# A change to a kernel

A Trainium2 kernel in raw Bass. Each change is traced through the code before it is run; then its result is given, and at the end why.

## The inputs

From the reference program:

~~~python
D_MODEL = 1024
BATCH = 1
SEQ = 256
DEPTH = 2
D_MIX = D_MODEL
CONV_CH = D_MIX // 2
SGU_CH = D_MIX - CONV_CH
CONV_GROUPS = 8
SGU_HEADS = 4
SGU_HEAD_DIM = SGU_CH // SGU_HEADS
CONV_WIDTH = 31
CHUNK = 128
D_IN = 2 * CONV_CH + 2 * SGU_CH
D_FF = 2816
N_EXPERTS = 8
TOP_K = 2
N_DENSE = (DEPTH + 1) // 2
N_MOE = DEPTH // 2
EPS = 1e-6
DEPTH_2 = 1
N_META = 16
BLOCK = 128
PAD = BLOCK - N_META
HEAD_DIM = 64
SB_HEADS = 8
SB_WIDTH = SB_HEADS * HEAD_DIM
SWA_Q_HEADS = 16
SWA_KV_HEADS = 2
SWA_GROUP = SWA_Q_HEADS // SWA_KV_HEADS
SWA_WIDTH = SWA_Q_HEADS * HEAD_DIM
SWA_KV_WIDTH = SWA_KV_HEADS * HEAD_DIM
WINDOW = 128
ROPE_THETA = 10000.0
RMS_EPS = 1e-6
SPLITS = (SB_WIDTH, SB_WIDTH, SB_WIDTH, SWA_WIDTH, SWA_KV_WIDTH, SWA_KV_WIDTH, SB_WIDTH, SWA_WIDTH, D_MODEL, D_MODEL)
IN_COLS = sum(SPLITS)
_drawn_inputs = setup_inputs
def setup_inputs(seed=0):
    out = dict(first_inputs(seed))
    for name, value in second_inputs(seed + 1).items():
        if name != "x":
            out[name + "_2"] = value
    return out
def setup_inputs(seed=0):
    import zlib
    import numpy as np
    out = dict(_drawn_inputs(seed))
    spreads = {}
    factors = {'conv_nb': 3.478,
     'sgu_nb': 3.863,
     'norm_gain_2': 7.977,
     'attn_sinks_2': 8.0,
     'final_norm_gain_2': 2.707}
    for name, (base, spread) in spreads.items():
        noise = np.random.default_rng([zlib.crc32(name.encode()), seed]).standard_normal(out[name].shape)
        drawn = base * np.exp(spread * noise) if base else spread * noise
        out[name] = __import__('jax').numpy.asarray(drawn.astype(out[name].dtype))
    for name, factor in factors.items():
        out[name] = (out[name] * factor).astype(out[name].dtype)
    return out
~~~

## The kernel

This version passes the check below. Parts that the changes do not touch are left out, as marked.

~~~python
import numpy as np
import concourse.bass as bass
from concourse import mybir
F32 = mybir.dt.float32
F32R = mybir.dt.float32r
BF16 = mybir.dt.bfloat16
I32 = mybir.dt.int32
ALU = mybir.AluOpType
ACT = mybir.ActivationFunctionType
AX = mybir.AxisListType
P = 128
T = 256
NB = T // P
D = 1024
KT = D // P
CC = 512
CT = CC // P
ZC = 4 * CC
TAPS = 31
# ... lines 20 to 22 left out
NE = 8
EPS = 1e-6
ITEMS = NE + (2 * T) // (P + 1)
NEG = -1e30
RAWS, SPLITS = 4, 3
RAWSB = 3
SLOT = 3072
MIX_CHUNKS = 12
FFN_CHUNKS = 24
TW = 352
HALF = FF // 2
HT = FT // 2
PIECES = ((0, 512), (512, 1024), (1024, HALF))
LAYER_CHUNKS = MIX_CHUNKS + FFN_CHUNKS
MOE0 = LAYER_CHUNKS + MIX_CHUNKS
SLOTB = 2048
BCH_IN, BCH_SB, BCH_SW, BCH_OUT = 25, 2, 4, 4
META = 16
HD = 64
# ... lines 42 to 48 left out
W2 = 512
TM = T + META
def constants():
    i = np.arange(P)
    ident = np.eye(P)
# ... lines 54 to 65 left out
    before = (i[:, None] < i[None, :]).astype(float)
    e = np.arange(NE)
    earlier = np.tile((e[None, :] < e[:, None]).astype(float).reshape(1, -1), (P, 1))
# ... lines 69 to 75 left out
    half = HD // 2
# ... lines 77 to 89 left out
def model_program(nc, a, out):
# ... lines 91 to 112 left out
    xT_hi, xT_lo = xTm_hi[:, :, 0:T], xTm_lo[:, :, 0:T]
    gain = place("gain", [P, D], F32)
    small = place("small", [P, 2 * P], F32)
    ident, iota = small[:, 0:P], small[:, P:2 * P]
    eps = place("eps", [P, 1], F32)
    sumsq = place("sumsq", [P, NB], F32)
    std = place("std", [P, NB], F32)
# ... lines 120 to 129 left out
    xn = nc.alloc_sbuf_tensor_at("xn", [P, NB, D], F32, offset=R0)
# ... lines 131 to 143 left out
    cols = place("cols", [P, 16 + CT * TAPS], F32, cur)
# ... lines 145 to 189 left out
    before, ones = croute[:, 0:P], croute[:, P:2 * P]
    earlier = croute[:, 2 * P:2 * P + NE * NE].rearrange("p (a b) -> p a b", a=NE)
# ... lines 192 to 209 left out
    which = place("which", [P, 3, NE], F32, cur)
# ... lines 211 to 246 left out
    rden = place("rden", [P, 8, 4], F32, cur)
# ... lines 248 to 257 left out
    ps = nc.alloc_psum_tensor("ps", [P, 8, 512], F32)
# ... lines 259 to 262 left out
    def sem(name):
        return nc.alloc_semaphore(name)
    w_landed = [sem(f"w_landed{s}") for s in range(RAWS)]
    hi_made, lo_made, w_used = sem("hi_made"), sem("lo_made"), sem("w_used")
    wb_landed = [sem(f"wb_landed{s}") for s in range(RAWSB)]
    bhi_made, blo_made, bw_used = sem("bhi_made"), sem("blo_made"), sem("bw_used")
# ... lines 269 to 275 left out
    std_made, rstd_made, xn_made = sem("std_made"), sem("rstd_made"), sem("xn_made")
    xt_filled, xt_hi, xt_lo = sem("xt_filled"), sem("xt_hi"), sem("xt_lo")
    acc_ready, x_made = sem("acc_ready"), sem("x_made")
# ... lines 279 to 294 left out
    ht_filled, ht_hi, ht_lo = sem("ht_filled"), sem("ht_hi"), sem("ht_lo")
    router_hi_made, router_lo_made = sem("router_hi_made"), sem("router_lo_made")
    logits_ready, logit_made, expo_made = sem("logits_ready"), sem("logit_made"), sem("expo_made")
    chosen_made, places_ready, routed = sem("chosen_made"), sem("places_ready"), sem("routed")
    xs_hi, xs_lo = sem("xs_hi"), sem("xs_lo")
    pick_made, rows_made = sem("pick_made"), sem("rows_made")
    g0_filled, g0_hi, g0_freed = sem("g0_filled"), sem("g0_hi"), sem("g0_freed")
# ... lines 302 to 308 stand in the diff
    SOLO_TILE, PE_TILE = 2, 3
    PAIR_STEPS = len(PAIR) * TAPS
    CONV_STEPS = PAIR_STEPS + TAPS + 1
    TILE_FILLS = 6
    GN_BANKS = ((2, 3), (4, 5))
    HC = CC // 2
    GATHER_BANKS = (4, 5, 6, 7)
# ... lines 316 to 321 left out
    def words(c):
        if c >= MOE0:
            j = (c - MOE0) % FFN_CHUNKS
            return 2 * HALF if j < 16 else D * len(half_tiles(j - 16))
# ... lines 326 to 328 left out
        return 8 * TW if j < 16 else D * len(down_tiles(j - 16))
# ... lines 330 to 356 left out
    def chunk(i, j):
        return MOE0 + FFN_CHUNKS * i + j
# ... lines 359 to 365 left out
    def load_item(sp, i, j, src):
        sp.wait_ge(lo_made, chunk(i, j - RAWS + 1))
        rows, width = src.shape[1], src.shape[2]
        sp.dma_start(slot_view(raw, j % RAWS, rows, width), src).then_inc(w_landed[j % RAWS], 16)
    def make_high(act, c):
        act.wait_ge(w_landed[c % RAWS], 16 * (c // RAWS + 1))
        if c >= SPLITS:
            act.wait_ge(w_used, c - SPLITS + 1)
        n = words(c)
        nc.scalar.activation(high[:, c % SPLITS, 0:n], raw[:, c % RAWS, 0:n], ACT.Copy).then_inc(hi_made, 1)
    def make_high_item(act, i, j):
        act.wait_ge(w_landed[j % RAWS], 16 * (MOE0 // RAWS + j // RAWS + 1) + i * (16 * FFN_CHUNKS // RAWS))
        act.wait_ge(w_used, chunk(i, j - SPLITS + 1))
# ... lines 379 to 385 left out
    def make_low_item(dve, i, j):
        dve.wait_ge(hi_made, chunk(i, j + 1))
# ... lines 388 to 390 left out
    def keep_warm(bank, count):
        for _ in range(count):
            nc.tensor.transpose(ps[:, bank, 0:P], ident, ident)
    def three(out, xh, xl, wh, wl, first, last):
        nc.tensor.matmul(out, xh, wh, start=first, stop=False)
        nc.tensor.matmul(out, xh, wl, start=False, stop=False)
        return nc.tensor.matmul(out, xl, wh, start=False, stop=last)
    def row_product(hT, lT, tiles, s, acc_of, blocks, first, last, rings=None, done=None):
        hr, lr = rings or (high, low)
        wh, wl = (slot_view(r, s, len(tiles), D) for r in (hr, lr))
# ... lines 401 to 421 left out
    X_AFTER = {20: (0, 1), 21: (1, 0)}
# ... lines 423 to 432 left out
    mv_filled, mv_read, half_filled, tile_read = sem("mv_filled"), sem("mv_read"), sem("half_filled"), sem("tile_read")
# ... lines 434 to 443 left out
    y_ready, merged_made, x2_made, out_written = sem("y_ready"), sem("merged_made"), sem("x2_made"), sem("out_written")
    upto, minus_ones = csec[:, 0:P], csec[:, P:2 * P]
    CHUNKS2 = BCH_IN + BCH_SB + BCH_SW + BCH_OUT
    def angle(n, which):
        first = 2 * P + 2 * HD * n + HD * which
        return csec[:, first:first + HD]
    V, KV, Q0, Q1, ZB, Z0, Z1, B0, B1, G0, G1 = range(11)
    TILE_CHUNKS = ((0, 1), (6,), (7, 8), (9, 10), (11, 12), (13, 14), (15, 16), (17, 18), (19, 20), (21, 22), (23, 24))
    COLUMN = {0: O_SBV, 2: O_SBK, 4: O_SBQ, 6: O_SWK, 7: O_SWQ, 9: O_SWQ + W2, 11: O_SBZ, 13: O_SWZ, 15: O_SWZ + W2,
              17: O_GSB, 19: O_GSB + W2, 21: O_GSW, 23: O_GSW + W2}
    FILL = (4, 5)
    EXPS = 5
    K_BANKS, Q_BANKS = (0, 1, 2, 3), (4, 5, 6, 7)
    SB_BANK, SB_META = (0, 6), (2, 3)
    PT_BANK, PV_BANK = 6, 7
    SB_OUT = (6, 7, 2, 3)
    SW_OUT = (0, 1, 4, 5)
    def tile_of(c):
        return next(n for n, cs in enumerate(TILE_CHUNKS) if c in cs)
    def input_source(c):
# ... lines 464 to 466 left out
        rows = slice(0, 4 * P) if c == first else slice(4 * P, 8 * P)
        return a["w_in_2"][0, rows, COLUMN[first]:COLUMN[first] + W2].rearrange("(t p) n -> p t n", p=P)
# ... lines 469 to 477 left out
    def second_loads(sp, n_items):
        sp.wait_ge(w_used, chunk(n_items, 0) - 4)
        sp.dma_start(gain_b[:, :], a["norm_gain_2"][0:1, :].to_broadcast([P, D])).then_inc(gain_b_landed, 16)
        for c in range(CHUNKS2):
            if c < 2:
                sp.wait_ge(lo_made, chunk(n_items, 0) - 3 + c)
            elif c >= RAWSB:
                sp.wait_ge(blo_made, c - RAWSB + 1)
            src = input_source(c) if c < BCH_IN else branch_source(c)
            sp.dma_start(slot_view(rawb, c % RAWSB, src.shape[1], src.shape[2]), src).then_inc(wb_landed[c % RAWSB], 16)
        for b in range(NB):
            sp.wait_ge(xn_made, 2 * NORMS - 1 + b)
            sp.dma_start(out[0, b * P:b * P + P, :], xn[:, b, :]).then_inc(out_written, 16)
        sp.wait_ge(out_written, 32)
    def second_small_loads(pool):
# ... lines 493 to 500 left out
        pool.tensor_copy(identb[:, :], ident).then_inc(masks_made, 1)
# ... lines 502 to 509 left out
    def second_scalar(act, n_items, prepare, norm_std, xt_high, finish):
        steps = [0]
        def step(ins):
            steps[0] += 1
            ins.then_inc(act_steps, 1)
            act.wait_ge(act_steps, steps[0])
        def high2(c):
            if c < 2:
                act.wait_ge(lo_made, chunk(n_items, 0) - 1 + c)
            act.wait_ge(wb_landed[c % RAWSB], 16 * (c // RAWSB + 1))
            if c >= SPLITS:
                act.wait_ge(bw_used, c - SPLITS + 1)
            nc.scalar.activation(highb[:, c % SPLITS, :], rawb[:, c % RAWSB, :], ACT.Copy).then_inc(bhi_made, 1)
        def read(n, b, func=ACT.Copy):
# ... lines 524 to 528 left out
            if b == 0 and n != KV:
                act.wait_ge(half_filled, n + 1 - (n > KV))
            else:
                act.wait_ge(bw_used, TILE_CHUNKS[n][-1] + 1)
            nc.scalar.activation(target, ps[:, FILL[b], 0:width], func).then_inc(tile_read, 1)
        def key_tile(t):
            if t < 3:
                act.wait_ge(col_filled, t + 1)
            else:
                act.wait_ge(bw_used, 4)
            nc.scalar.activation(sbkT[:, t, :], ps[:, K_BANKS[t], 0:TM], ACT.Copy).then_inc(kt_made, 1)
        def query_tile(t):
            if t < 3:
                act.wait_ge(col_filled, 3 + t + 1)
            else:
                act.wait_ge(bw_used, 6)
            nc.scalar.activation(sbqT[:, t, :], ps[:, Q_BANKS[t], 0:T], ACT.Copy, scale=HD ** -0.5).then_inc(qt_made, 1)
        def sb_log(p):
# ... lines 547 to 552 left out
            nc.scalar.activation(sb_x[:, u, :, :], sb_x[:, u, :, :], ACT.Ln, bias=one[:, 0:1]).then_inc(sb_log_made, 1)
            nc.scalar.activation(sb_xm[:, u, :], sb_xm[:, u, :], ACT.Ln, bias=one[0:META, 0:1]).then_inc(sb_log_made, 1)
# ... lines 555 to 559 left out
        def query_fill(n):
            act.wait_ge(qk_filled, n + 2)
            nc.scalar.activation(swqT[:, 2 * n:2 * n + 2, :], ps[:, 2 - n % 2, :].rearrange("p (t n) -> p t n", t=2), ACT.Copy,
                                 scale=HD ** -0.5).then_inc(qk_act, 1)
        def sw_exp(h):
# ... lines 565 to 569 left out
            for n in range(4):
                nc.scalar.activation(prob[:, u, n, :], ps[:, s + n % 2, n // 2 * T:n // 2 * T + T], ACT.Exp,
                                     bias=nmax[:, u, n:n + 1], accum_out=den[:, u, n:n + 1]).then_inc(prob_made, 1)
# ... lines 573 to 590 left out
        finish(n_items, last=True)
        high2(2)
        prepare(ACT.Sqrt)
        act.wait_ge(moe_added, 2)
        norm_std(4, 0)
        norm_std(4, 1)
        act.wait_ge(xn_made, 9)
        norm_std(5, 0)
        norm_std(5, 1)
        nc.scalar.preload_act_table_set("natural_log_exp_and_others")
        xt_high(4, 0)
        xt_high(4, 1)
        high2(3)
        read(V, 0)
        high2(4)
        read(V, 1)
        high2(5)
        key_tile(0)
        key_tile(1)
        key_tile(2)
        high2(6)
        key_tile(3)
# ... lines 613 to 620 left out
        nc.scalar.activation(meta_v[:, SBW:], ps[0:META, FILL[0], 2 * KVW:4 * KVW], ACT.Copy).then_inc(mv_read, 1)
# ... lines 622 to 673 left out
        nc.scalar.activation(gsig[:, 1, :, 0:W2], gsig[:, 1, :, 0:W2], ACT.Sigmoid).then_inc(gsig_made, 1)
# ... lines 675 to 677 left out
        for c in range(27, 32):
            high2(c)
        high2(32)
        xt_high(5, 0, SB_OUT)
        high2(33)
        xt_high(5, 1, SB_OUT)
        high2(34)
# ... lines 685 to 691 stand in the diff
                dve.wait_ge(w_used, chunk(n_items, 0) - 2 + c)
            dve.wait_ge(bhi_made, c + 1)
            nc.vector.tensor_tensor(lowb[:, c % SPLITS, :], rawb[:, c % RAWSB, :], f(highb[:, c % SPLITS, :]),
                                    ALU.subtract).then_inc(blo_made, 1)
        def rotate(rows, src, heads, n):
            half = HD // 2
            v3 = src.rearrange("p (h d) -> p h d", h=heads)
# ... lines 699 to 717 left out
        def rope_queries(n):
            dve.wait_ge(tile_read, 2 * n + 2)
            for b in range(NB):
                rotate(P, qkv[:, b, W2 * (n - Q0):W2 * (n - Q0) + W2], SWH // 2, b).then_inc(rope_q, 1)
# ... lines 722 to 750 left out
        def sw_den(h):
# ... lines 752 to 754 left out
            nc.vector.reciprocal(rden[:, h, :], rden[:, h, :]).then_inc(den_made, 1)
# ... lines 756 to 760 left out
        def sw_read(h):
# ... lines 762 to 766 left out
            nc.vector.tensor_tensor(qkv[:, b, first:first + 4 * HD].rearrange("p (h d) -> p h d", h=4),
                                    ps[:, PV_BANK, u * 4 * HD:(u + 1) * 4 * HD].rearrange("p (h d) -> p h d", h=4),
                                    rden[:, h, :].rearrange("p (h o) -> p h o", o=1).to_broadcast([P, 4, HD]),
# ... lines 770 to 784 left out
        low2(0)
        low2(1)
        add_last_item()
        nc.vector.memset(one[:, :], 1.0).then_inc(region_free, 1)
        dve.wait_ge(moe_added, 4)
        norm_sum(4)
        norm_apply(4, x, 0)
        norm_apply(4, x, 1)
        dve.wait_ge(xn_made, 10)
# ... lines 794 to 802 stand in the diff
            low2(c)
        sb_m(0)
        rope_keys()
        low2(9)
        sb_m(1)
        low2(10)
        rope_queries(Q0)
        sb_read(0)
        low2(11)
        sb_m(2)
        sb_read(1)
        low2(12)
        rope_queries(Q1)
        low2(13)
        sb_m(3)
        sb_read(2)
        low2(14)
        low2(15)
# ... lines 821 to 823 left out
        low2(16)
        query_fill(3)
        sw_max(0)
        low2(17)
# ... lines 828 to 831 left out
        low2(18)
# ... lines 833 to 835 left out
        low2(19)
        for h in range(1, 6):
# ... lines 838 to 841 left out
            low2(19 + h)
# ... lines 843 to 849 left out
        low2(25)
        sw_read(7)
        sw_gate(1)
        sb_low()
        low2(26)
        sw_low(1)
        low2(27)
        for b in range(NB):
            for half in range(2):
                c = slice(half * 512, half * 512 + 512)
# ... lines 860 to 866 stand in the diff
            g2 = gsig[:, 1, b, c]
            if b == 0:
                dve.wait_ge(y_ready, 1)
            else:
                dve.wait_ge(bw_used, BCH_IN + BCH_SB + BCH_SW)
            dve.wait_ge(gsig_made, 2)
            dve.wait_ge(tile_read, 22)
            step(nc.vector.tensor_tensor(g2, ps[:, SW_OUT[2 * b + half], :], g2, ALU.mult))
# ... lines 875 to 882 stand in the diff
        low2(34)
        def add_last(b):
            for half in range(2):
                part = x[:, b, half * 512:half * 512 + 512]
# ... lines 887 to 899 stand in the diff
        def wide(c, rows=4, width=W2):
            return tuple(slot_view(r, c % SPLITS, rows, width) for r in (highb, lowb))
        def meta_values(c, bank, first, rows, width):
            pe.wait_ge(blo_made, c + 1)
            wh, wl = wide(c, rows, width)
            for k in range(rows):
                kt = 4 * (c % 2) + k if rows == 4 else k
                mm = three(ps[0:META, bank, first:first + width], xTm_hi[:, kt, T:TM], xTm_lo[:, kt, T:TM], wh[:, k, :], wl[:, k, :],
                           kt == 0, kt == KT - 1)
            return mm
        def block(c, b, rows=4, width=W2):
            wh, wl = wide(c, rows, width)
            second_half = c == TILE_CHUNKS[tile_of(c)][-1]
            for k in range(rows):
                kt = 4 * second_half + k if rows == 4 else k
                mm = three(ps[:, FILL[b], 0:width], xT_hi[:, kt, b * P:b * P + P], xT_lo[:, kt, b * P:b * P + P],
                           wh[:, k, :], wl[:, k, :], kt == 0, kt == KT - 1)
            return mm
        def fill(c):
            n = tile_of(c)
            first, last = c == TILE_CHUNKS[n][0], c == TILE_CHUNKS[n][-1]
            pe.wait_ge(blo_made, c + 1)
            for b in range(NB):
                if first:
                    pe.wait_ge(tile_read, 2 * (n - 1) + b + 1)
                    if n == Q0 and b == 0:
                        pe.wait_ge(mv_read, 2)
                mm = block(c, b)
                if last and b == 0:
                    mm.then_inc(half_filled, 1)
            mm.then_inc(bw_used, 1)
        def values():
            for c in range(2):
# ... lines 933 to 946 stand in the diff
            for t in range(4):
                if not c % 2 and banks[t] in FILL:
                    pe.wait_ge(tile_read, FILL.index(banks[t]) + 1)
                for k in range(4):
                    kt = 4 * (c % 2) + k
                    o, cols = ps[:, banks[t], 0:width], slice(t * P, t * P + P)
                    nc.tensor.matmul(o, wh[:, k, cols], xTm_hi[:, kt, 0:width], start=kt == 0, stop=False)
                    nc.tensor.matmul(o, wh[:, k, cols], xTm_lo[:, kt, 0:width], start=False, stop=False)
                    mm = nc.tensor.matmul(o, wl[:, k, cols], xTm_hi[:, kt, 0:width], start=False, stop=kt == KT - 1)
                if c % 2 and t < 3:
                    mm.then_inc(col_filled, 1)
            mm.then_inc(bw_used, 1)
        def keys_values():
            c = TILE_CHUNKS[KV][0]
            pe.wait_ge(blo_made, c + 1)
            pe.wait_ge(qt_made, 1)
            block(c, 0, KT, 2 * KVW)
            meta_values(c, FILL[0], 2 * KVW, KT, 2 * KVW).then_inc(mv_filled, 1)
            pe.wait_ge(qt_made, 2)
            block(c, 1, KT, 2 * KVW).then_inc(bw_used, 1)
# ... lines 967 to 1108 left out
        def branch_block(c, b, tiles, hT, lT, banks, first, last):
            wh, wl = wide(c, 2, D)
            for n, t in enumerate(tiles):
                for half in range(2):
                    cols = slice(half * 512, half * 512 + 512)
                    mm = three(ps[:, banks[2 * b + half], :], hT[:, t, b * P:b * P + P], lT[:, t, b * P:b * P + P],
                               wh[:, n, cols], wl[:, n, cols], first and n == 0, last and n == len(tiles) - 1)
            return mm
        last_item()
        meta_values(0, 3, 0, 4, W2)
        meta_values(1, 3, 0, 4, W2).then_inc(mv_filled, 1)
# ... lines 1120 to 1169 left out
        for n in range(BCH_SB):
            c = BCH_IN + n
            pe.wait_ge(blo_made, c + 1)
            for b in range(NB):
                mm = branch_block(c, b, (2 * n, 2 * n + 1), sbT_hi, sbT_lo, SB_OUT, n == 0, n == BCH_SB - 1)
            mm.then_inc(bw_used, 1)
        pe.wait_ge(ot_lo, 6)
        pe.wait_ge(tile_read, 22)
        for n in range(BCH_SW):
            c = BCH_IN + BCH_SB + n
            pe.wait_ge(blo_made, c + 1)
            for b in range(NB):
                mm = branch_block(c, b, (2 * n, 2 * n + 1), osT_hi, osT_lo, SW_OUT, n == 0, n == BCH_SW - 1)
                if b == 0 and n == BCH_SW - 1:
                    mm.then_inc(y_ready, 1)
            mm.then_inc(bw_used, 1)
        def merged_transposes(b):
            pe.wait_ge(merged_made, 4 + 2 * b + 2)
            for m in range(2):
                for kk in range(4):
# ... lines 1190 to 1211 stand in the diff
    def dense_transposes(pe, j):
        for m in DENSE_AFTER.get(j, ()):
            pe.wait_ge(mult_made, 2 * (-(-(2 * m + 2) * P // TW)))
            if m >= 2:
                pe.wait_ge(ht_lo, m - 1)
            for kk in range(2):
                t = (2 * m + kk) % (4 * TW // P)
                for b in range(NB):
                    mm = nc.tensor.transpose(ps[:, TP[m % 2], (2 * kk + b) * P:(2 * kk + b + 1) * P],
                                             h[:, b, t * P:t * P + P], ident)
            mm.then_inc(ht_filled, 1)
    with nc.Block() as block:
        @block.sync
        def _(sp):
            for b in range(NB):
                sp.dma_start(x[:, b, :], a["x"][0, b * P:b * P + P, :]).then_inc(x_landed[b], 16)
            sp.dma_start(gain[:, :], a["norm_mix"][0:1, :].to_broadcast([P, D])).then_inc(gain_landed[0], 16)
            sp.dma_start(small[:, :], a["c_small"]).then_inc(small_landed, 16)
            c = 0
            for l in range(2):
# ... lines 1232 to 1234 left out
                if l == 0:
                    for j in range(FFN_CHUNKS):
                        load(sp, c, ffn_source(j))
                        c += 1
                        if 4 <= j < 16:
                            zero = a["c_zero"][0:1, :].to_broadcast([P, D])
# ... lines 1241 to 1261 left out
            n_items = sp.value_load(plan[0:1, 3:4], min_val=NE - 1, max_val=ITEMS - 1) + 1
# ... lines 1263 to 1271 left out
        def _(pool):
            def load_gain(n, src):
                pool.wait_ge(xn_made, 2 * n)
                pool.dma_start(gain[:, :], src.to_broadcast([P, D])).then_inc(gain_landed[1], 16)
# ... lines 1276 to 1308 left out
            for r in range(2):
                for b in range(NB):
                    pool.indirect_dma_start(xs, bass.IndirectOffsetOnAxis(row_idx[:, r, b:b + 1], 0), xn[:, b, :],
                                            None).then_inc(xs_landed, 16)
            pool.wait_ge(routed, 1)
            n_items = pool.value_load(plan[0:1, 3:4], min_val=NE - 1, max_val=ITEMS - 1) + 1
            pool.wait_ge(eo_landed, 16 * n_items)
            pool.wait_ge(g0_filled, 5)
            pool.tensor_tensor(turn[:, :], eps[:, :], eps[:, :], ALU.add).then_inc(pool_steps, 1)
# ... lines 1318 to 1321 left out
                                            bass.IndirectOffsetOnAxis(row_idx[:, r, b:b + 1], 0)).then_inc(y_landed, 16)
            pool.wait_ge(y_landed, 16 * 2 * NB)
            for r, y in enumerate((y_first, y_second)):
                for b in range(NB):
                    pool.tensor_scalar(y[:, b, :], y[:, b, :], row_gate[:, r, b:b + 1], None, ALU.mult).then_inc(y_scaled, 1)
            for r, y in enumerate((y_first, y_second)):
                for b in range(NB):
# ... lines 1329 to 1334 stand in the diff
            pool.wait_ge(pool_steps, 2)
            second_small_loads(pool)
            load_gain(5, a["final_norm_gain_2"].rearrange("(o d) -> o d", o=1))
            second_meta_keys(pool)
        @block.scalar
        def _(act):
            made = [0]
# ... lines 1342 to 1346 left out
            def prepare(func):
                tables[0] += 1
                nc.scalar.activation(unused[:, tables[0] - 1:tables[0]], eps[:, :], func)
            def norm_std(n, b):
                if b == 0 or n in (1, 2, 3):
                    if b:
                        act.wait_ge(x_made, 4 * n)
                    nc.scalar.activation(xn[:, b, :], x[:, b, :], ACT.Square, accum_out=sumsq[:, b:b + 1]).then_inc(sumsq_made[b], 1)
                act.wait_ge(sumsq_made[b], n + 1)
                nc.scalar.activation(std[:, b:b + 1], sumsq[:, b:b + 1], ACT.Sqrt, bias=eps[:, 0:1], scale=1.0 / D).then_inc(std_made, 1)
            def xt_high(tn, b, banks=(4, 5, 6, 7)):
                for m in range(2):
                    act.wait_ge(xt_filled, 4 * tn + 2 * b + m + 1)
                    nc.scalar.activation(xT_hi[:, 4 * m:4 * m + 4, b * P:b * P + P],
                                         ps[:, banks[2 * b + m], :].rearrange("p (t n) -> p t n", t=4), ACT.Copy).then_inc(xt_hi, 1)
# ... lines 1362 to 1368 left out
            def mixer(l):
                c0 = LAYER_CHUNKS * l
                def gate(t):
                    if t % 2:
                        act.wait_ge(w_used, c0 + t)
# ... lines 1374 to 1376 left out
                def group_norm(m):
                    pair = slice(2 * m, 2 * m + 2)
# ... lines 1379 to 1382 left out
                    nc.scalar.activation(sq[:, pair, :], ps[:, centred, :].rearrange("p (t n) -> p t n", t=2),
                                         ACT.Square).then_inc(sq_made, 1)
# ... lines 1385 to 1388 left out
                    nc.scalar.activation(std8[:, :], ps[0:8, var, 0:T], ACT.Sqrt, bias=eps[0:8, 0:1]).then_inc(std8_made, 1)
# ... lines 1390 to 1392 left out
                    for t in (2 * m, 2 * m + 1):
                        nc.scalar.activation(sq[:, t, :], yT[:, t, :], ACT.Silu, scale=cols[:, 8 + t:9 + t],
                                             bias=cols[:, 12 + t:13 + t]).then_inc(cs_made, 1)
                    act.wait_ge(cs_made, 4 * l + 2 * m + 2)
                    nc.scalar.activation(xT_hi[:, pair, :], sq[:, pair, :], ACT.Copy).then_inc(cat_hi, 1)
# ... lines 1398 to 1409 left out
                for b in range(NB):
                    if b == 0:
                        act.wait_ge(tile_filled, TILE_FILLS * l + 5)
                    else:
                        act.wait_ge(w_used, c0 + 6)
# ... lines 1415 to 1418 left out
                nc.scalar.activation(vstd[:, :], vmv[:, :, 1], ACT.Sqrt, bias=eps[:, 0:1]).then_inc(vstd_made, 1)
                for n in range(NB * SH):
                    act.wait_ge(vnorm_ready, l + 1)
                    b, hh = n // SH, n % SH
                    part = v[:, b, hh * P:hh * P + P]
                    nc.scalar.activation(part, part, ACT.Identity, bias=vmv[:, n, 0:1], scale=vrstd[:, n:n + 1]).then_inc(vnorm_made, 1)
                high_upto(c0 + 9)
                for b in range(NB):
                    if b == 0:
                        act.wait_ge(tile_filled, TILE_FILLS * l + 6)
                    else:
                        act.wait_ge(w_used, c0 + 8)
# ... lines 1431 to 1434 left out
                nc.scalar.activation(yT[:, PE_TILE, :], ps[:, 6, 0:T], ACT.Identity,
                                     bias=cols[:, 4 + PE_TILE:5 + PE_TILE]).then_inc(y2_made, 1)
# ... lines 1437 to 1443 left out
            act.dma_start(gain_m[:, :], a["norm_gain_2"][0:1, :].to_broadcast([META, D])).then_inc(meta_landed, 16)
# ... lines 1445 to 1450 left out
            nc.scalar.activation(xm_junk[:, :], xm[:, :], ACT.Square, accum_out=meta_s[:, 0:1]).then_inc(meta_sum, 1)
            act.wait_ge(meta_sum, 1)
            nc.scalar.activation(meta_s[:, 1:2], meta_s[:, 0:1], ACT.Sqrt, bias=eps[0:META, 0:1], scale=1.0 / D).then_inc(meta_std, 1)
# ... lines 1454 to 1456 left out
            c0 = MIX_CHUNKS
# ... lines 1458 to 1461 left out
            def dense_silu(q):
                for b in range(NB):
                    act.wait_ge(w_used, MIX_CHUNKS + 2 * q + 1)
# ... lines 1465 to 1483 left out
            def token_high(b):
                act.wait_ge(xn_made, 2 * 3 + b + 1)
                nc.scalar.activation(xn_hi[:, b, :], xn[:, b, :], ACT.Copy).then_inc(xs_hi, 1)
# ... lines 1487 to 1494 left out
            def item(i, mh):
# ... lines 1496 to 1501 left out
                for j in range(3, FFN_CHUNKS + 2):
# ... lines 1503 to 1505 left out
                    if c in (3, 11):
                        half = c // 8
                        act.wait_ge(w_used, chunk(i, c) + 1)
# ... lines 1509 to 1521 left out
                    if c in X_AFTER:
                        part, bank = X_AFTER[c]
                        act.wait_ge(tp_filled, fill_no(i, 6 + part) + 1)
                        nc.scalar.activation(xe_hi[:, 4 * part:4 * part + 4, :],
                                                 ps[:, bank, :].rearrange("p (t n) -> p t n", t=4), ACT.Copy).then_inc(tp_hi, 1)
            def finish(i, last=False):
                act.wait_ge(w_used, chunk(i, 0))
# ... lines 1529 to 1550 left out
            n_items = act.value_load(plan[0:1, 3:4], min_val=NE - 1, max_val=ITEMS - 1) + 1
# ... lines 1552 to 1556 left out
        def _(dve):
# ... lines 1558 to 1563 left out
            def step(ins):
                steps[0] += 1
                ins.then_inc(dve_steps, 1)
                dve.wait_ge(dve_steps, steps[0])
            def norm_sum(n):
                nc.vector.tensor_tensor_reduce(out=xn[:, 1, :], in0=x[:, 1, :], in1=x[:, 1, :], scale=1.0, scalar=0.0,
                                               op0=ALU.mult, op1=ALU.add, accum_out=sumsq[:, 1:2]).then_inc(sumsq_made[1], 1)
            def norm_apply(n, target, b):
                dve.wait_ge(std_made, 2 * n + b + 1)
                nc.vector.reciprocal(rstd[:, b:b + 1], std[:, b:b + 1]).then_inc(rstd_made, 1)
# ... lines 1574 to 1580 left out
            def xt_low(tn, b, banks=(4, 5, 6, 7)):
                for m in range(2):
                    dve.wait_ge(xt_hi, 4 * tn + 2 * b + m + 1)
                    nc.vector.tensor_tensor(xT_lo[:, 4 * m:4 * m + 4, b * P:b * P + P],
                                            ps[:, banks[2 * b + m], :].rearrange("p (t n) -> p t n", t=4),
                                            f(xT_hi[:, 4 * m:4 * m + 4, b * P:b * P + P]), ALU.subtract).then_inc(xt_lo, 1)
            def add_output(n, b):
                for half in range(2):
                    part = x[:, b, half * 512:half * 512 + 512]
                    if b == 0:
                        dve.wait_ge(acc_ready, n + 1)
                    else:
                        dve.wait_ge(w_used, (MIX_CHUNKS, LAYER_CHUNKS, MOE0)[n])
                    nc.vector.tensor_tensor(part, part, ps[:, DOWN[2 * b + half], :], ALU.add).then_inc(x_made, 1)
# ... lines 1595 to 1609 left out
            def token_low(b):
                dve.wait_ge(xs_hi, b + 1)
                nc.vector.tensor_tensor(xn_lo[:, b, :], xn[:, b, :], f(xn_hi[:, b, :]), ALU.subtract).then_inc(xs_lo, 1)
            def mixer(l):
                c0 = LAYER_CHUNKS * l
                base = CONV_STEPS * l
                def gated(t):
                    dve.wait_ge(sig_made, 4 * l + t + 1)
                    if t % 2:
                        dve.wait_ge(w_used, c0 + t + 1)
# ... lines 1620 to 1633 left out
                def solo_taps(first_tap, last_tap):
                    t = SOLO_TILE
                    for k in range(first_tap, last_tap):
                        w, src = cols[:, 16 + TAPS * t + k:17 + TAPS * t + k], cT[:, t, k:k + T]
                        part = (yT if k % 2 == 0 else sq)[:, t, :]
# ... lines 1639 to 1654 left out
                def group_scale(m):
                    pair = slice(2 * m, 2 * m + 2)
# ... lines 1657 to 1660 left out
                def conv_low(m):
                    dve.wait_ge(cat_hi, 4 * l + 3 + m)
                    nc.vector.tensor_tensor(xT_lo[:, 2 * m:2 * m + 2, :], sq[:, 2 * m:2 * m + 2, :],
                                            f(xT_hi[:, 2 * m:2 * m + 2, :]), ALU.subtract).then_inc(cat_lo, 1)
# ... lines 1665 to 1670 left out
                nc.vector.tensor_copy(cols[:, :], ps[:, 6, 0:16 + CT * TAPS]).then_inc(prep_made, 1)
# ... lines 1672 to 1713 left out
                for b in range(NB):
                    dve.wait_ge(sp_filled, 2 * l + b + 1)
                    dve.wait_ge(u_made, 2 * l + b + 1)
                    for hh in range(SH):
                        part = u[:, b, hh * P:hh * P + P]
# ... lines 1719 to 1723 left out
                for m in range(2):
                    dve.wait_ge(cat_hi, 4 * l + m + 1)
                    nc.vector.tensor_tensor(xT_lo[:, 4 + 2 * m:6 + 2 * m, :], ps[:, TP[m], :].rearrange("p (t n) -> p t n", t=2),
                                            f(xT_hi[:, 4 + 2 * m:6 + 2 * m, :]), ALU.subtract).then_inc(cat_lo, 1)
# ... lines 1728 to 1739 left out
            nc.vector.memset(eps[:, :], EPS).then_inc(eps_made, 1)
# ... lines 1741 to 1755 left out
            c0 = MIX_CHUNKS
            for j in range(FFN_CHUNKS):
                low_upto(c0 + min(j + 2, FFN_CHUNKS))
                if j < 16 and j % 2 == 1:
                    q = j // 2
                    for b in range(NB):
                        dve.wait_ge(w_used, MIX_CHUNKS + 2 * q + 2)
                        dve.wait_ge(silu_made, 2 * q + b + 1)
                        part = h[:, b, (q % 4) * TW:(q % 4) * TW + TW]
                        nc.vector.tensor_tensor(part, part, ps[:, 2 + b, 0:TW], ALU.mult).then_inc(mult_made, 1)
# ... lines 1766 to 1804 left out
            def item(i, ml):
# ... lines 1806 to 1809 left out
                for j in range(3, FFN_CHUNKS + 2):
# ... lines 1811 to 1821 left out
                    if c in (7, 15):
                        half = c // 8
                        dve.wait_ge(w_used, chunk(i, c) + 1)
                        for t, (lo, hi) in enumerate(PIECES):
                            dve.wait_ge(esilu_made, 6 * i + 3 * half + t + 1)
                            part = eh[:, half * HALF + lo:half * HALF + hi]
                            nc.vector.tensor_tensor(part, part, ps[:, 3 + t, 0:hi - lo], ALU.mult).then_inc(emult_made, 1)
# ... lines 1829 to 1836 left out
                    if c in X_AFTER:
                        part, bank = X_AFTER[c]
                        dve.wait_ge(tp_hi, fill_no(i, 6 + part) + 1)
# ... lines 1840 to 1878 left out
            for k in range(ITEMS - NE):
                step(nc.vector.scalar_tensor_tensor(which[:, k, :], crowd_at[:, :], float(k), crowd[:, :], ALU.is_equal, ALU.mult))
                step(nc.vector.tensor_tensor_reduce(out=dots[:, k, :], in0=which[:, k, :], in1=number, scale=1.0, scalar=0.0,
                                                    op0=ALU.mult, op1=ALU.add, accum_out=planf[:, k:k + 1]))
# ... lines 1883 to 1890 left out
            n_items = dve.value_load(plan[0:1, 3:4], min_val=NE - 1, max_val=ITEMS - 1) + 1
            with dve.Fori(NE, ITEMS) as i:
                with dve.If(i < n_items):
                    item(i, low_item)
            def add_last_item():
                for half in range(2):
                    c = slice(half * 512, half * 512 + 512)
                    dve.wait_ge(eo_made, 2 * n_items - 1 + half)
                    nc.vector.tensor_tensor(eo_lo[:, c], ps[:, 6 + half, :], f(eo_hi[:, c]), ALU.subtract).then_inc(eo_lo_made, 1)
                for b in range(NB):
                    for half in range(2):
                        part = x[:, b, half * 512:half * 512 + 512]
                        dve.wait_ge(y_added, 2 * NB)
                        dve.wait_ge(last_filled, 2 * b + half + 1)
                        nc.vector.scalar_tensor_tensor(part, ps[:, LAST_BANKS[2 * b + half], :], row_gate[:, 1, b:b + 1], part, ALU.mult,
                                                       ALU.add).then_inc(moe_added, 1)
            second_vector(dve, n_items, step, norm_sum, norm_apply, xt_low, add_last_item)
        @block.tensor
        def _(pe):
            def norm_transposes(n, tn, b):
                pe.wait_ge(xn_made, 2 * n + b + 1)
                for m in range(2):
                    for kk in range(4):
                        k = 4 * m + kk
                        mm = nc.tensor.transpose(ps[:, 4 + 2 * b + m, kk * P:kk * P + P], xn[:, b, k * P:k * P + P], ident)
                    mm.then_inc(xt_filled, 1)
            def token_transposes(src, banks, count):
                for m in range(2):
                    for kk in range(2):
                        for b in range(NB):
                            t = 2 * m + kk
                            mm = nc.tensor.transpose(ps[:, banks[m], (2 * kk + b) * P:(2 * kk + b + 1) * P],
                                                     src[:, b, t * P:t * P + P], ident)
                    mm.then_inc(count, 1)
            def mixer(l):
                c0 = LAYER_CHUNKS * l
                def turned(j):
                    c = c0 + j
                    pe.wait_ge(lo_made, c + 1)
                    wh, wl = (slot_view(r, c % SPLITS, KT, HC) for r in (high, low))
                    for t in range(2):
                        o, chans = ps[:, 2 * (j % 2) + t, 0:T], slice(t * P, t * P + P)
                        for k in range(KT):
                            nc.tensor.matmul(o, wh[:, k, chans], xT_hi[:, k, :], start=k == 0, stop=False)
                            nc.tensor.matmul(o, wh[:, k, chans], xT_lo[:, k, :], start=False, stop=False)
                            mm = nc.tensor.matmul(o, wl[:, k, chans], xT_hi[:, k, :], start=False, stop=k == KT - 1)
                        if t == 0:
                            mm.then_inc(tile_filled, 1)
                    mm.then_inc(w_used, 1)
                def by_token(j):
                    c, kh = c0 + j, j % 2
                    pe.wait_ge(lo_made, c + 1)
                    wh, wl = (slot_view(r, c % SPLITS, 4, CC) for r in (high, low))
# ... lines 1944 to 1950 left out
                    mm.then_inc(w_used, 1)
# ... lines 1952 to 1989 left out
                def out_chunk(n):
# ... lines 1991 to 1993 left out
                    if n == 2:
# ... lines 1995 to 2003 left out
                        mm.then_inc(w_used, 1)
# ... lines 2005 to 2007 left out
                    mm.then_inc(w_used, 1)
# ... lines 2009 to 2012 left out
                pe.wait_ge(xt_lo, 8 * l + 4)
# ... lines 2014 to 2062 left out
            c0 = MIX_CHUNKS
            for j in range(16):
# ... lines 2065 to 2070 left out
                wh, wl = (slot_view(r, c % SPLITS, KT, TW) for r in (high, low))
# ... lines 2072 to 2077 left out
                if j == 0:
                    keep_warm(3, 10)
                    norm_transposes(1, 1, 0)
                    pe.wait_ge(xt_lo, 4 + 2)
# ... lines 2082 to 2085 left out
                    pe.wait_ge(xt_lo, 4 + 4)
# ... lines 2087 to 2090 left out
                mm.then_inc(w_used, 1)
                dense_transposes(pe, j)
            for d in range(6):
# ... lines 2094 to 2099 left out
                row_product(hT_hi, hT_lo, tiles, c % SPLITS, lambda b, half: DOWN[2 * b + half], NB, d == 0,
                            False).then_inc(w_used, 1)
                dense_transposes(pe, 16 + d)
            pe.wait_ge(ht_lo, FT // 2)
            for b in range(NB):
                for d in (6, 7):
                    c = c0 + 16 + d
                    pe.wait_ge(lo_made, c + 1)
                    wh, wl = (slot_view(r, c % SPLITS, len(down_tiles(d)), D) for r in (high, low))
# ... lines 2109 to 2113 left out
                    if b:
                        mm.then_inc(w_used, 1)
                if b == 0:
                    mm.then_inc(acc_ready, 1)
# ... lines 2118 to 2129 left out
            pe.wait_ge(xt_lo, 12 + 2)
# ... lines 2131 to 2134 left out
            pe.wait_ge(xt_lo, 12 + 4)
# ... lines 2136 to 2153 left out
            def token_tiles(i, part, bank):
                pe.wait_ge(xg_landed, 16 * (i + 1))
                pe.wait_ge(tp_freed, fill_no(i, 5 + part))
# ... lines 2157 to 2160 left out
            def item(i):
                first = isinstance(i, int)
                for j in range(16):
                    g, up, half = j // 4, j // 4 % 2, j // 8
                    pe.wait_ge(lo_made, chunk(i, j) + 1)
# ... lines 2166 to 2175 left out
                    wh, wl = (slot_view(r, j % SPLITS, 2, HALF) for r in (high, low))
# ... lines 2177 to 2181 left out
                    mm.then_inc(w_used, 1)
# ... lines 2183 to 2188 left out
                for d in range(8):
                    j = 16 + d
                    tiles = half_tiles(d)
                    pe.wait_ge(lo_made, chunk(i, j) + 1)
                    pe.wait_ge(tp_freed, fill_no(i, max(batch_of(tiles[-1]), 2)) + 1)
                    row_product(eT_hi, eT_lo, tiles, j % SPLITS, lambda b, half: 6 + half, 1, d == 0,
                                d == 7).then_inc(w_used, 1)
# ... lines 2196 to 2219 left out
            n_items = pe.value_load(plan[0:1, 3:4], min_val=NE - 1, max_val=ITEMS - 1) + 1
# ... lines 2221 to 2249 left out
~~~

## The check

Each version is built for the chip and then run in the instruction-level simulator with its race detector on. The run must end, and the outputs must be finite and agree with the reference within bounds. A version can fail by a data race, a semaphore race, a deadlock, NaN or inf, wrong values, a read of memory that it has not written, or a refusal by the build. The simulator fills memory that was never written with NaN and refuses most reads of bytes that still belong to an earlier tile.

## Change 1, to the kernel above

~~~diff
--- before.py
+++ after.py
@@ -302,7 +302,7 @@
     zero_landed, xs_landed, xg_landed = sem("zero_landed"), sem("xs_landed"), sem("xg_landed")
     eo_made, eo_landed, moe_added = sem("eo_made"), sem("eo_landed"), sem("moe_added")
     eo_lo_made, last_filled, y_landed = sem("eo_lo_made"), sem("last_filled"), sem("y_landed")
-    y_scaled, y_added = sem("y_scaled"), sem("y_added")
+    y_scaled, y_added, out_half = sem("y_scaled"), sem("y_added"), sem("out_half")
     tp_filled, tp_hi, tp_freed = sem("tp_filled"), sem("tp_hi"), sem("tp_freed")
     esilu_made, emult_made = sem("esilu_made"), sem("emult_made")
     PAIR = (0, 1)
@@ -685,7 +685,14 @@
         prepare(ACT.Sqrt)
         act.wait_ge(x2_made, 2)
         norm_std(6, 0)
-        norm_std(6, 1)
+        part = rden[:, 0, 0:2]
+        for half in range(2):
+            act.wait_ge(x2_made, 3 + half)
+            step(nc.scalar.activation(xn[:, 1, half * 512:half * 512 + 512], x[:, 1, half * 512:half * 512 + 512], ACT.Square,
+                                      accum_out=part[:, half:half + 1]))
+            if half == 0:
+                step(nc.scalar.activation(sumsq[:, 1:2], part[:, 0:1], ACT.Identity, bias=eps[:, 0:1], scale=1.0 / D))
+        nc.scalar.activation(std[:, 1:2], part[:, 1:2], ACT.Sqrt, bias=sumsq[:, 1:2], scale=1.0 / D).then_inc(std_made, 1)
     def second_vector(dve, n_items, step, norm_sum, norm_apply, xt_low, add_last_item):
         def low2(c):
             if c < 2:
@@ -794,9 +801,9 @@
         norm_sum(5)
         norm_apply(5, xn, 0)
         norm_apply(5, xn, 1)
-        low2(2)
         xt_low(4, 0)
         xt_low(4, 1)
+        low2(2)
         dve.wait_ge(mv_filled, 1)
         nc.vector.tensor_copy(meta_v[:, 0:SBW], ps[0:META, 3, :]).then_inc(mv_read, 1)
         for c in range(3, 9):
@@ -860,7 +867,7 @@
                 dve.wait_ge(bw_used, BCH_IN + BCH_SB)
                 dve.wait_ge(gsig_made, 1)
                 nc.vector.tensor_tensor(merged[:, b, c], ps[:, SB_OUT[2 * b + half], :], gsig[:, 0, b, c], ALU.mult).then_inc(merged_made, 1)
-        for c in range(28, 33):
+        for c in range(28, 32):
             low2(c)
         def add_branch(b, half):
             c = slice(half * 512, half * 512 + 512)
@@ -875,8 +882,9 @@
             nc.vector.tensor_tensor(merged[:, b, c], merged[:, b, c], g2, ALU.add).then_inc(merged_made, 1)
         add_branch(0, 0)
         add_branch(0, 1)
+        low2(32)
+        xt_low(5, 0, SB_OUT)
         add_branch(1, 0)
-        xt_low(5, 0, SB_OUT)
         add_branch(1, 1)
         xt_low(5, 1, SB_OUT)
         low2(33)
@@ -887,13 +895,11 @@
                 if b == 0:
                     dve.wait_ge(acc_ready, 4)
                 else:
-                    dve.wait_ge(bw_used, CHUNKS2)
+                    dve.wait_ge(out_half, half + 1)
                 nc.vector.tensor_tensor(part, part, ps[:, SW_OUT[2 * b + half], :], ALU.add).then_inc(x2_made, 1)
         add_last(0)
         norm_apply(6, xn, 0)
         add_last(1)
-        dve.wait_ge(x2_made, 4)
-        norm_sum(6)
         norm_apply(6, xn, 1)
     def second_tensor(pe, n_items, norm_transposes, last_item):
         mmx = dict(skip_group_check=True)
@@ -933,14 +939,22 @@
                 pe.wait_ge(blo_made, c + 1)
             for b in range(NB):
                 norm_transposes(5, 4, b)
-            for b in range(NB):
-                pe.wait_ge(xt_lo, 16 + 2 * b + 2)
-                for c in range(2):
-                    mm = block(c, b)
-                    if b:
-                        mm.then_inc(bw_used, 1)
-                    elif c:
-                        mm.then_inc(half_filled, 1)
+            o = ps[:, FILL[0], 0:W2]
+            for c in range(2):
+                pe.wait_ge(xt_hi, 16 + c + 1)
+                wh, _ = wide(c)
+                for k in range(4):
+                    nc.tensor.matmul(o, xT_hi[:, 4 * c + k, 0:P], wh[:, k, :], start=c == 0 and k == 0, stop=False)
+            for c in range(2):
+                pe.wait_ge(xt_lo, 16 + c + 1)
+                wh, wl = wide(c)
+                for k in range(4):
+                    nc.tensor.matmul(o, xT_hi[:, 4 * c + k, 0:P], wl[:, k, :], start=False, stop=False)
+                    mm = nc.tensor.matmul(o, xT_lo[:, 4 * c + k, 0:P], wh[:, k, :], start=False, stop=c == 1 and k == 3)
+            mm.then_inc(half_filled, 1)
+            pe.wait_ge(xt_lo, 16 + 4)
+            for c in range(2):
+                block(c, 1).then_inc(bw_used, 1)
         def columns(c, banks, width):
             pe.wait_ge(blo_made, c + 1)
             wh, wl = wide(c)
@@ -1190,22 +1204,55 @@
                     k = 4 * m + kk
                     mm = nc.tensor.transpose(ps[:, SB_OUT[2 * b + m], kk * P:kk * P + P], merged[:, b, k * P:k * P + P], ident)
                 mm.then_inc(xt_filled, 1)
-        keep_warm(SB_OUT[2], 20)
-        for pair in range(2):
-            c0 = CHUNKS2 - BCH_OUT + 2 * pair
-            for b in range(NB):
-                if pair == 0:
-                    merged_transposes(b)
-                    pe.wait_ge(xt_lo, 20 + 2 * b + 2)
+        keep_warm(SB_OUT[2], 10)
+        c0 = CHUNKS2 - BCH_OUT
+        def out_products(c, n, b, half, which):
+            wh, wl = wide(c, 2, D)
+            t = 2 * (c - c0) + n
+            cols = slice(half * 512, half * 512 + 512)
+            xh, xl = xT_hi[:, t, b * P:b * P + P], xT_lo[:, t, b * P:b * P + P]
+            o = ps[:, SW_OUT[2 * b + half], :]
+            if 0 in which:
+                mm = nc.tensor.matmul(o, xh, wh[:, n, cols], start=t == 0, stop=False)
+            if 1 in which:
+                nc.tensor.matmul(o, xh, wl[:, n, cols], start=False, stop=False)
+                mm = nc.tensor.matmul(o, xl, wh[:, n, cols], start=False, stop=t == KT - 1)
+            return mm
+        merged_transposes(0)
+        pe.wait_ge(bhi_made, c0 + 1)
+        pe.wait_ge(xt_hi, 20 + 1)
+        for n in range(2):
+            for half in range(2):
+                out_products(c0, n, 0, half, (0,))
+        pe.wait_ge(blo_made, c0 + 1)
+        pe.wait_ge(xt_lo, 20 + 1)
+        for n in range(2):
+            for half in range(2):
+                out_products(c0, n, 0, half, (1,))
+        pe.wait_ge(blo_made, c0 + 2)
+        for half in range(2):
+            out_products(c0 + 1, 0, 0, half, (0, 1))
+        merged_transposes(1)
+        for half in range(2):
+            out_products(c0 + 1, 1, 0, half, (0, 1))
+        for c in (c0, c0 + 1):
+            pe.wait_ge(xt_lo, 20 + 2 + c - c0 + 1)
+            for n in range(2):
+                for half in range(2):
+                    mm = out_products(c, n, 1, half, (0, 1))
+            mm.then_inc(bw_used, 1)
+        pe.wait_ge(xt_lo, 20 + 2)
+        for c in (c0 + 2, c0 + 3):
+            pe.wait_ge(blo_made, c + 1)
+            for n in range(2):
+                for half in range(2):
+                    mm = out_products(c, n, 0, half, (0, 1))
+        mm.then_inc(acc_ready, 1)
+        for half in range(2):
+            for c in (c0 + 2, c0 + 3):
                 for n in range(2):
-                    c = c0 + n
-                    pe.wait_ge(blo_made, c + 1)
-                    t = 2 * (2 * pair + n)
-                    mm = branch_block(c, b, (t, t + 1), xT_hi, xT_lo, SW_OUT, pair == 0 and n == 0, pair == 1 and n == 1)
-                    if b:
-                        mm.then_inc(bw_used, 1)
-                    elif pair and n:
-                        mm.then_inc(acc_ready, 1)
+                    mm = out_products(c, n, 1, half, (0, 1))
+            mm.then_inc(out_half, 1)
     DENSE_AFTER = {2: (0,), 4: (1,), 6: (2, 3), 8: (4,), 10: (5,), 12: (6, 7), 14: (8,), 16: (9, 10)}
     def dense_free(q):
         return -(-(-(-TW * (q - 3) // P)) // 2)
@@ -1329,6 +1376,7 @@
                     pool.wait_ge(y_scaled, NB * r + b + 1)
                     if r:
                         pool.wait_ge(y_added, b + 1)
+                    pool.wait_ge(w_used, chunk(n_items, 5 + 4 * (NB * r + b) - FFN_CHUNKS))
                     pool.tensor_tensor(x[:, b, :], x[:, b, :], y[:, b, :], ALU.add).then_inc(y_added, 1)
             pool.wait_ge(eo_made, 2 * n_items)
             pool.tensor_tensor(turn[:, :], eps[:, :], eps[:, :], ALU.add).then_inc(pool_steps, 1)
~~~

### Trace

1. The hunks in order.
 - Semaphores: adds `out_half`.
 - ACT tail: replaces `norm_std(6, 1)` by two half squares of `x[:, 1]`. It touches `xn[:, 1]`, `rden[:, 0, 0:2]`, `sumsq[:, 1:2]`, `std[:, 1:2]`, `x2_made` 3 and 4, `act_steps` and `std_made`.
 - DVE: `low2(2)` moves behind `xt_low(4, 0)` and `xt_low(4, 1)`.
 - DVE: `low2(32)` moves behind `add_branch(0, 1)`, and `xt_low(5, 0)` moves ahead of `add_branch(1, 0)`.
 - DVE tail: `add_last(1)` waits on `out_half` instead of `bw_used`; the wait for `x2_made` 4 and `norm_sum(6)` go.
 - PE `values()`: block 0 is written out by hand into `ps[:, FILL[0], 0:W2]`, with waits on `xt_hi` 17, 18 and `xt_lo` 17, 18; block 1 follows.
 - PE output projection: reordered through `out_products`, banks 0, 1, 4, 5; `bw_used` rises only for the first two chunks; `acc_ready` and `out_half` mark the ends.
 - Pool: a `w_used` wait before each `x` addition.

2. ACT tail. Can `part[:, 0:1]` be read before it lands? Each square goes through `step`, which waits on `act_steps` for its own completion. The Identity gives `part0 / D + eps` in `sumsq[:, 1:2]`, also stepped, and the Sqrt adds `part1 / D`. The sum is the same mean square plus EPS. The operands are fp32 in SBUF, with `[P, 1]` biases, legal on ScalarE. `x2_made` 3 and 4 come from the two halves of `add_last(1)`, so each half is written before its square.

3. The removed DVE wait. Does `norm_apply(6, xn, 1)` still see finished data? It waits for `std_made` 14, which ACT raises after its wait for `x2_made` 4 and after both squares have completed. The junk writes to `xn[:, 1]` are therefore done as well. The placements around `rden` are left out, so aliasing there cannot be traced.

4. The moved `low2(2)`. Does anything needed by `xt_low(4, ·)` wait on it? ACT runs `xt_high(4, 0)` and `xt_high(4, 1)` before `high2(3)`, and `high2(2)` earlier still. PE in `values()` waits for `blo_made` 1 and 2 only. No cycle forms.

5. Output projection, `c0 = 31`. `high2(33)` needs `bw_used` 31, which the SW chunks supply. `high2(34)` needs 32, raised after chunk 31's block 1 product. That product needs `xt_lo` 23, hence `xt_high(5, 1)`, which ACT issues before `high2(34)`, and `merged_transposes(1)`, which PE issues earlier. `merged_transposes(1)` follows a wait for `blo_made` 33; DVE issues `low2(32)` right after `add_branch(0, 1)`, whose waits are independent of that transpose. The chain moves.

6. Banks there. Block 0 goes to banks 0 and 1, already read by `add_branch(0, ·)` because `merged_transposes(0)` waits for `merged_made` 6. Block 1 goes to 4 and 5, behind `merged_made` 8. The transposes use 6, 7 and then 2, 3. Start is set at `t == 0` once per bank and stop at `t == 7`. `out_half` 1 marks bank 4 finished while PE continues in bank 5, so `add_last(1)` never meets PE in one bank. Final `bw_used` is 33; the one printed wait for 35 was removed, and no other printed wait exceeds 32.

7. `values()`, block 0. `norm_transposes(5, 4, 0)` writes banks `4 + 2 * b + m`, so m=0 is bank 4 and m=1 is bank 5; block 1 uses 6 and 7. `xt_high(4, 0)` and `xt_low(4, 0)` use the default `banks=(4, 5, 6, 7)`, so both read bank 4 for m=0. `FILL = (4, 5)`, hence `o = ps[:, 4, 0:512]`.

8. Which reads of bank 4 are complete when PE first writes `o`? For c=0 PE executes `pe.wait_ge(xt_hi, 16 + c + 1)`, that is 17. That proves ACT's read for m=0 is complete. DVE's `xt_low(4, 0)` begins its m=0 pass on the very same condition, `dve.wait_ge(xt_hi, 17)`, then subtracts `ps[:, 4, :]` and raises `xt_lo` to 17. PE's first matmul has `start=True` and overwrites all 512 columns.

9. Does any other wait put PE behind that DVE read? The `blo_made` 2 wait stems from `low2(1)`, which DVE ran long before. `norm_transposes(5, 4, 1)` waits for `xn_made` 12, raised before `xt_low(4, 0)` is issued. For c=1 PE waits for `xt_hi` 18, still ACT only. The first `xt_lo` wait, 17, stands after eight matmuls have already written bank 4. The old code had `pe.wait_ge(xt_lo, 16 + 2 * b + 2)`, or 18, before `block(0, 0)`; that ordering is gone. The PE write and DVE read are unordered. The Trainium skill's PSUM page says that a TensorE write and a VectorE read on one bank and quadrant at once raise `PSUM_COLLISION`, and that PSUM must be semaphore-guarded by bank. Here even the bytes are the same.

10. Block 1 of `values()` writes bank 5 behind `xt_lo` 20, past every DVE read of banks 4 to 7. Its data waits are complete too.

11. Pool wait: the targets are `chunk(n_items, -19)`, `-15`, `-11` and `-7`, all counts inside the last item. `last_item`'s body is left out; the printed lines show no dependence of those chunks on `y_added`. Nothing there ranks above step 9.

12. Ranking: the finding of steps 8 and 9 holds on every schedule, because two engines are released by the same `xt_hi` 17, one to read bank 4 and the other to overwrite it. The race detector should report this before any value comparison. Wrong low halves in `xT_lo` would be the consequence if it went unreported. The forecast is a data race on PSUM bank 4.

Verdict before the run: it fails with a data race (chance of passing: 3 in 100).

### Result

The version failed with a data race.

~~~text
PsumBankConflict: PSUM bank conflict (core 0): PE WRITE(ps) and the earlier DVE READ(ps) both use PSUM bank 4, partitions 0-31, and nothing orders them: the earlier instruction is DVE instruction #794 and engine PE is only synchronized with DVE instructions through #793.
Prior Instruction I-3767 : DVE TensorTensor wait:S[xt_hi]>=17 out=[dt.float32r@xTm_lo_57_set:[[2176, 128], [272, 4], [1, 128]]] in=[dt.float32@ps_set+2048:[[4096, 128], [1, 512]], dt.float32@xTm_hi_56_set:[[2176, 128], [272, 4], [1, 128]]] op=AluOpType.subtract  update:S[xt_lo]++1
Current Instruction I-8332 :  PE Matmult wait:S[xt_hi]>=17 out=[dt.float32@ps_set+2048:[[4096, 128], [1, 512]]] in=[dt.float32r@highb_53_set:[[6144, 128], [1, 512]], dt.float32r@xTm_hi_56_set:[[2176, 128], [1, 128]]] start_tensor_calc=True stop_tensor_calc=False tile_size=(128, 128) tile_position=(0, 0) 
~~~

## Trying a fix

Steps 8 and 9 found this fault: DVE #794, the `xt_low(4, 0)` subtract of `ps[:, 4, :]`, and the first block 0 matmul of `values()` both wait only for `xt_hi` 17. PE must wait for `xt_lo` 17 before writing `o`.

~~~diff
--- before.py
+++ after.py
@@ -941,4 +941,5 @@
                 norm_transposes(5, 4, b)
             o = ps[:, FILL[0], 0:W2]
+            pe.wait_ge(xt_lo, 16 + 1)
             for c in range(2):
                 pe.wait_ge(xt_hi, 16 + c + 1)
~~~

`xt_lo` 17 is raised by the very subtract that reads bank 4, so PE's first write comes after it. Bank 5 is read by the m=1 subtract, but block 0 never writes it, and block 1 waits for `xt_lo` 20. DVE's first pass needs only ACT and transposes PE has already issued, so no cycle forms. The output banks check out on printed lines; aliasing of `xn` and `rden` in left-out lines remains the main risk. Chance of passing: 87 in 100.

The patched version passed the check.

The run confirms that the added wait orders the read of bank 4 before its overwrite, and that no second fault shows; the patched version was not run on a chip. It cures the fault and puts all eight high products of block 0 behind that subtract; they can still run ahead of the m=1 subtract. With both `o` and the transposes that this subtract reads in bank 4, PE has to wait; a free bank for `o`, with `read(V, 0)` moved along, would need no wait for that subtract.

## Why change 1 failed

The deciding rule is the PSUM page's: guard PSUM by semaphore per bank and quadrant, against every other engine that still reads or writes there. Before the change, the wait for `xt_lo` 18 ahead of `block(0, 0)` put both DVE reads of block 0 first. A run on a chip could go wrong where the two accesses overlap: that page describes `PSUM_COLLISION` with wrong reads, and the `start=True` matmul overwrites bytes that DVE still needs.

The trace in hindsight. The forecast was right, and steps 8 and 9 decided it. Step 3 left the placements around `rden` open and step 11 the body of `last_item`, both in left-out lines. The failing run stops at the bank conflict and settles neither; the repair touches neither place, and the patched version carries both, so the simulator accepts them there. The loss of low halves named in step 12 was not run.

To carry over. When a matmul is started earlier by replacing a wait on the last reader (`xt_lo`) with one on the first reader (`xt_hi`), check that its output bank is not one the later reader still has to read.
